# A change to a kernel

A Trainium2 kernel in Tile. Each change is traced through the code before it is run; then its result is given, and at the end why.

## The inputs

From the reference program:

~~~python
D_MODEL = 1024
BATCH = 1
SEQ = 2048
DEPTH = 1
GRID_W = 64
HEAD_DIM = 64
NA_HEADS = D_MODEL // 256
NA_WIDTH = NA_HEADS * HEAD_DIM
NA_KR_MAX = 8
NA_KC = 16
MLA_HEADS = D_MODEL // 128
MLA_NOPE = 64
MLA_ROPE = 32
MLA_V = 64
MLA_Q_RANK = 384
MLA_KV_RANK = 256
MLA_WIDTH = MLA_HEADS * MLA_V
ROPE_THETA = 10000.0
Q_BLOCK = 128
CONV_WIDTH = D_MODEL // 4
CONV_K = 3
D_MIX = NA_WIDTH + MLA_WIDTH + CONV_WIDTH
D_IN = 3 * NA_WIDTH + MLA_Q_RANK + MLA_KV_RANK + MLA_ROPE + 3 * CONV_WIDTH
OUT_GROUPS = D_MIX // HEAD_DIM
D_FF = -(-8 * D_MODEL // (3 * 256)) * 256
EPS = 1e-6
kernel_name = 'hybrid_na_mla_shortconv_encoder'
_drawn_inputs = setup_inputs
def setup_inputs(seed: int = 0) -> dict:
    key = jax.random.key(seed)
    ks = jax.random.split(key, 24)
    f32 = jnp.float32
    def dense(k, shape, fan_in, mult=1.0):
        return jax.random.normal(k, shape, f32) * (mult * fan_in ** -0.5)
    def gain(k, shape):
        return 1.0 + 0.05 * jax.random.normal(k, shape, f32)
    def small(k, shape, s):
        return s * jax.random.normal(k, shape, f32)
    L = DEPTH
    return {
        'x': jax.random.normal(ks[0], (BATCH, SEQ, D_MODEL), f32),
        'c': jax.random.normal(ks[1], (BATCH, D_MODEL), f32),
        'positions': jnp.broadcast_to(jnp.arange(SEQ, dtype=jnp.int32), (BATCH, SEQ)),
        'norm1_g': gain(ks[2], (L, D_MODEL)),
        'norm2_g': gain(ks[3], (L, D_MODEL)),
        'w_ada': dense(ks[4], (L, D_MODEL, 6 * D_MODEL), D_MODEL, 0.5),
        'b_ada': small(ks[5], (L, 6 * D_MODEL), 0.02),
        'w_in': dense(ks[6], (L, D_MODEL, D_IN), D_MODEL),
        'na_q_g': gain(ks[7], (L, HEAD_DIM)),
        'na_k_g': gain(ks[8], (L, HEAD_DIM)),
        'na_rpb': small(ks[9], (L, NA_HEADS, 2 * NA_KR_MAX - 1, 2 * NA_KC - 1), 0.05),
        'mla_q_a_g': gain(ks[10], (L, MLA_Q_RANK)),
        'mla_kv_a_g': gain(ks[11], (L, MLA_KV_RANK)),
        'mla_w_uq': dense(ks[12], (L, MLA_Q_RANK, MLA_HEADS * (MLA_NOPE + MLA_ROPE)), MLA_Q_RANK),
        'mla_w_ukv': dense(ks[13], (L, MLA_KV_RANK, MLA_HEADS * (MLA_NOPE + MLA_V)), MLA_KV_RANK),
        'mla_qn_g': gain(ks[14], (L, MLA_NOPE)),
        'mla_kn_g': gain(ks[15], (L, MLA_NOPE)),
        'mla_qr_g': gain(ks[16], (L, MLA_ROPE)),
        'mla_kr_g': gain(ks[17], (L, MLA_ROPE)),
        'conv_w': dense(ks[18], (L, CONV_K, CONV_WIDTH), CONV_K),
        'conv_b': small(ks[19], (L, CONV_WIDTH), 0.02),
        'out_norm_g': gain(ks[20], (L, D_MIX)),
        'w_out': dense(ks[21], (L, D_MIX, D_MODEL), D_MIX),
        'w_gu': dense(ks[22], (L, D_MODEL, 2 * D_FF), D_MODEL),
        'w_down': dense(ks[23], (L, D_FF, D_MODEL), D_FF),
    }
def setup_inputs(seed=0):
    import zlib
    import numpy as np
    out = dict(_drawn_inputs(seed))
    spreads = {}
    factors = {'norm1_g': 3.715,
     'norm2_g': 4.034,
     'na_q_g': 8.0,
     'na_k_g': 8.0,
     'na_rpb': 8.0,
     'mla_q_a_g': 8.0,
     'mla_kv_a_g': 5.076,
     'mla_qn_g': 8.0,
     'mla_kn_g': 8.0,
     'mla_qr_g': 8.0,
     'mla_kr_g': 8.0,
     'conv_b': 64.0,
     'out_norm_g': 4.079}
    for name, (base, spread) in spreads.items():
        noise = np.random.default_rng([zlib.crc32(name.encode()), seed]).standard_normal(out[name].shape)
        drawn = base * np.exp(spread * noise) if base else spread * noise
        out[name] = __import__('jax').numpy.asarray(drawn.astype(out[name].dtype))
    for name, factor in factors.items():
        out[name] = (out[name] * factor).astype(out[name].dtype)
    return out
~~~

## The kernel

This version passes the check below. Parts that the changes do not touch are left out, as marked.

~~~python
import math
from collections import deque
from contextlib import ExitStack
from functools import partial
import numpy as np
import concourse.bass as bass
import concourse.tile as tile
from concourse import mybir
from concourse.masks import make_identity
from concourse._compat import with_exitstack
F32 = mybir.dt.float32
F32R = mybir.dt.float32r
# ... lines 13 to 20 left out
P = 128
T = 2048
D = 1024
KD = D // P
CH = 512
NCH = T // CH
NTT = CH // P
# ... lines 28 to 30 left out
NOPE = 64
ROPE = 32
# ... lines 33 to 68 left out
def encoder_trunk(ctx: ExitStack, tc: tile.TileContext, x, cols, pos, inv, rg, ind, sel, b_ada, w_ada, w_adat, crow, w_in, w_conv3,
# ... lines 70 to 72 left out
    dma = nc.sync.dma_start
    const = ctx.enter_context(tc.tile_pool(name="const", bufs=1))
# ... lines 75 to 88 left out
    ident = const.tile([P, P], F32, name="ident")
# ... lines 90 to 100 left out
    a2 = const.tile([P, KD], F32, name="a2")
    b2 = const.tile([P, KD], F32, name="b2")
    g1b = const.tile([P, D], F32, name="g1b")
    g2b = const.tile([P, D], F32, name="g2b")
# ... lines 105 to 108 left out
    def rstd(dst, ssq, n, inv_n):
        g.tensor_scalar(dst, ssq, inv_n, EPS, ALU.mult, ALU.add)
        g.tensor_tensor(out=dst, in0=dst, in1=mh[:, 0:1].broadcast_to([P, n]), op=ALU.pow)
    with ExitStack() as c1:
        mk = lambda name, bufs, **kw: c1.enter_context(tc.tile_pool(name=name, bufs=bufs, reuse_waits="tile", **kw))
# ... lines 114 to 119 left out
        small = mk("small", 4)
# ... lines 121 to 125 left out
        ev = mk("ev", 2)
# ... lines 127 to 131 left out
            return banks["tp"].tile([P, CH], F32, name="tp")
# ... lines 133 to 156 left out
        def ada_rows(dst, c0, j):
            js = slice(j * CH, (j + 1) * CH)
            st = {}
            def load(k0):
                if k0 == 0:
                    dma(dst[:, js], b_ada[:, c0 + j * CH:c0 + (j + 1) * CH].broadcast_to([P, CH]))
                    st["acc"] = adacc.tile([P, CH], F32, name="acc")
                acc = st["acc"]
                wt = ada.tile([P, 2, CH], F32, name="wt")
                dma(wt, w_ada[k0 * P:(k0 + 2) * P, c0 + j * CH:c0 + (j + 1) * CH].rearrange("(k p) n -> p k n", p=P))
                for k in range(2):
                    ck = cact[:, k0 + k:k0 + k + 1]
                    if k0 + k == 0:
                        v.tensor_scalar(acc, wt[:, k], ck, None, ALU.mult)
                    else:
                        v.scalar_tensor_tensor(acc, wt[:, k], ck, acc, ALU.mult, ALU.add)
# ... lines 173 to 220 left out
        def split_w(raw, kk, n, eng=v):
# ... lines 222 to 238 left out
        def split_upto(n, eng=v):
# ... lines 240 to 249 left out
        side, slow, rare, ticks = deque(), deque(), deque(), [0]
# ... lines 251 to 261 left out
        def tok_major(ps, hT, nk, n, k, hi, lo):
            first, last = k == 0, k == nk - 1
# ... lines 264 to 278 left out
        def proj(hT, nk, n, before=None):
# ... lines 280 to 293 left out
        def split_scaled(tp, hi, lo, gcol, w=P):
# ... lines 295 to 298 left out
        def load_x(c, t, xt):
            xx = xp.tile([P, D], F32, name="xx")
# ... lines 301 to 315 left out
        def modulate(tp, hT, f, eng, scalar=False):
# ... lines 317 to 326 left out
        def p_cq(c, ps, then=None):
            cq = tm.tile([P, NTT, QR], F32, name="cq")
            ss = small.tile([P, NTT], F32, name="ssq")
# ... lines 330 to 335 left out
            rs = small.tile([P, NTT], F32, name="rsq")
# ... lines 337 to 340 left out
        def t_cq(c, cq, cqT):
            def flip(k):
                tp = transposes(lambda t: cq[:, t, k * P:(k + 1) * P], P)
                th = latq.tile([P, CH], F32R, name="cqh")
                tl = latq.tile([P, CH], F32R, name="cql")
                split_scaled(tp, th, tl, colt[:, C_QA + k:C_QA + k + 1])
                cqT.append((th, tl))
            side.extend(partial(flip, k) for k in range(QR // P))
        NKV = KVR + ROPE
        def p_ckv(c, hT):
            ps = proj(hT, KD, NKV)
            ckv = tm.tile([P, NTT, NKV], F32, name="ckv")
            ss = small.tile([P, 2 * NTT], F32, name="ssk")
            for t in range(NTT):
# ... lines 355 to 357 left out
                s.activation(junk[:, KVR:NKV], ckv[:, t, KVR:], AF.Square,
                             accum_out=ss[:, NTT + t:NTT + t + 1])
            rs = small.tile([P, 2 * NTT], F32, name="rsk")
# ... lines 361 to 374 left out
        def t_ckv(c, a, ckvT):
            ckv, kr = a
            csl = slice(c * CH, (c + 1) * CH)
            def flip(k):
                tp = transposes(lambda t: ckv[:, t, k * P:(k + 1) * P], P)
                th = lat.tile([P, CH], F32R, name="ckh")
                tl = lat.tile([P, CH], F32R, name="ckl")
                split_scaled(tp, th, tl, colt[:, C_KVA + k:C_KVA + k + 1])
                ckvT.append((th, tl))
# ... lines 384 to 392 left out
        def heads_norm(ps):
            qk = tm.tile([P, NTT, CH], F32, name="qk")
            ss = small.tile([P, NTT, 8], F32, name="ssn")
# ... lines 396 to 400 left out
            rs = small.tile([P, NTT, 8], F32, name="rsn")
# ... lines 402 to 409 left out
        def t_nqk(c, qk):
            csl = slice(c * CH, (c + 1) * CH)
            def flip(j):
                tp = transposes(lambda t: qk[:, t, j * P:(j + 1) * P], P)
                eh = ev.tile([P, CH], F32R, name="eh")
                el = ev.tile([P, CH], F32R, name="el")
                if j < 2:
                    tv = tp.rearrange("p (r a b) -> p a r b", a=4, b=16)
                    ehv = eh.rearrange("p (a r b) -> p a r b", a=4, b=16)
                    s.activation(ehv, tv, AF.Copy, scale=gnq)
                    tg = junkp.tile([P, CH], F32, name="hf", bufs=2)
                    v.tensor_scalar(tg.rearrange("p (a r b) -> p a r b", a=4, b=16), tv, gnq, None, ALU.mult)
                    g.tensor_tensor(out=el, in0=tg, in1=eh.bitcast(F32), op=ALU.subtract)
                else:
                    split_scaled(tp, eh, el, colt[:, C_NK:C_NK + 1])
                psl = slice((j % 2) * P, (j % 2 + 1) * P)
                dma((nqh if j < 2 else nkhd)[psl, csl], eh.bitcast(F32))
                dma((nql if j < 2 else nkld)[psl, csl], el.bitcast(F32))
# ... lines 428 to 438 left out
        def feat_major(ps, hT, k, hi, lo):
            first, last = k == 0, k == KD - 1
# ... lines 441 to 458 left out
        def conv(c, j, ps, gc=None):
            tok0 = c * CH
            ut = cv.tile([P, CH + 4], F32, name="ut")
            gb = cv.tile([P, CH + 2], F32, name="gb")
# ... lines 463 to 488 left out
        def p_uq(c, cqT, grp):
            ps = proj(cqT, QR // P, QR)
            ss = small.tile([P, 2, NTT * 4], F32, name="ssu")
# ... lines 492 to 504 left out
            rs = small.tile([P, 2, NTT * 4], F32, name="rsu")
# ... lines 506 to 521 left out
        def t_uq(c, a, grp):
            qn, qrr = a
            csl = slice(c * CH, (c + 1) * CH)
            def flip(j):
                tp = transposes(lambda t: qn[:, t, 2 * j:2 * j + 2].rearrange("p h d -> p (h d)"), P)
                eh = ev.tile([P, CH], F32R, name="eh")
                el = ev.tile([P, CH], F32R, name="el")
                split_scaled(tp, eh, el, colt[:, C_QN:C_QN + 1])
                psl = slice((grp * 2 + j) * P, (grp * 2 + j + 1) * P)
                dma(qnh[psl, csl], eh.bitcast(F32))
                dma(qnl[psl, csl], el.bitcast(F32))
# ... lines 533 to 544 left out
        def t_kn(c, kn):
            csl = slice(c * CH, (c + 1) * CH)
            def flip(j):
                tp = transposes(lambda t: kn[:, t, j * P:(j + 1) * P], P)
                eh = ev.tile([P, CH], F32R, name="eh")
                el = ev.tile([P, CH], F32R, name="el")
                split_scaled(tp, eh, el, colt[:, C_KN:C_KN + 1])
                psl = slice(j * P, (j + 1) * P)
                dma(knh[psl, csl], eh.bitcast(F32))
                dma(knl[psl, csl], el.bitcast(F32))
# ... lines 555 to 568 left out
        for c in range(NCH):
# ... lines 570 to 582 left out
            if c < NCH - 1:
                queue_w(cols_of(w_ukv, CH, CH), 2, CH)
        cb = adacc.tile([P, D], F32, name="cb")
        hT = []
        with ExitStack() as c0:
            for name, n in (("tp", 1), ("mm", 7)):
                banks[name] = c0.enter_context(tc.tile_pool(name=name + "0", bufs=n, reuse_waits="tile", space=PSUM))
            with tc.manual_schedule(engines={ET.PE, ET.Activation, ET.DVE, ET.Pool, ET.SP}):
                dma(cb, crow.broadcast_to([P, D]))
# ... lines 592 to 602 left out
                ada_cols(0, 0, wts.pop(0)[1], 1, a1, b1, C_N1)
# ... lines 604 to 606 left out
                for f in range(KD):
# ... lines 608 to 616 left out
                    if f + 1 < KD:
                        for e, wt in enumerate(wts.pop(f + 1)):
# ... lines 619 to 632 left out
        banks.update(tp=mk("ptp", 2, space=PSUM), mm=mk("pmm", 6, space=PSUM))
        rest = [lambda f=f, e=e: ada_cols(1, f, ada_load(1, f, e), e, a2, b2, C_N2)
                for f in range(KD) for e in range(2)]
        for d, c0 in ((g1b, 2 * D), (g2b, 5 * D)):
# ... lines 637 to 645 left out
        with tc.manual_schedule(engines={ET.PE, ET.SP}):
            for c in range(NCH):
                lastc = c == NCH - 1
# ... lines 649 to 655 left out
                if not lastc:
                    xn, hn = [], []
                    slow.extendleft([lambda xn=xn: scale_x(xn, stats_x(xn))]
                                    + [partial(load_x, c + 1, t, xn) for t in reversed(range(NTT))])
# ... lines 660 to 674 left out
                if c == 0:
                    rare.extend(rest)
# ... lines 677 to 681 left out
                if not lastc:
                    later(5 - len(side))
                    side.extend([partial(flip_h, xn, hn, KD)] * 5)
# ... lines 685 to 689 left out
            while rare:
                rare.popleft()()
    SC = QKD ** -0.5
    c4 = ctx.enter_context(ExitStack())
    mk4 = lambda name, bufs, **kw: c4.enter_context(tc.tile_pool(name=name, bufs=bufs, reuse_waits="tile", **kw))
    with ExitStack() as c3:
        mk3 = lambda name, bufs, **kw: c3.enter_context(tc.tile_pool(name=name, bufs=bufs, reuse_waits="tile", **kw))
# ... lines 697 to 699 left out
        def load_head(h):
# ... lines 701 to 706 left out
            ns, rs = slice(h * NOPE, (h + 1) * NOPE), slice(h * ROPE, (h + 1) * ROPE)
            dma(qh[:NOPE].bitcast(F32), qnh[ns])
            dma(qh[NOPE:QKD].bitcast(F32), qrh[rs])
# ... lines 710 to 712 left out
            dma(ql[NOPE:].bitcast(F32), qrl[rs])
# ... lines 714 to 722 left out
            ps = pmx.tile([P, 2, CH], F32, name="ps")
# ... lines 724 to 729 left out
        mla = [(h, qc) for h in range(MH) for qc in range(NCH)]
        mxs = {}
        with ExitStack() as c2:
            mk = lambda name, bufs, **kw: c2.enter_context(tc.tile_pool(name=name, bufs=bufs, reuse_waits="tile", **kw))
# ... lines 734 to 743 left out
            bias, nqs, vts, ots = {}, {}, {}, {}
# ... lines 745 to 751 left out
            def load_unit(r, cg):
                r0, nr = RWIN[r]
                c0, wc = CWIN[cg]
                nq = nqp.tile([P, NAH, P], F32R, name="nq")
                for e in range(2):
                    dma(nq[e * HD:(e + 1) * HD].bitcast(F32), heads_of((nqh, nql)[e], r * CH + cg * P, P))
                nqs[(r, cg)] = nq
# ... lines 759 to 763 left out
                vts[(r, cg)] = vt
                load_bias((RCAT[r], CCAT[cg]))
            def load_bias(key):
                if key not in bias:
# ... lines 768 to 770 left out
                    bias[key] = bt
            def scores(r, cg, h):
                r0, nr = RWIN[r]
                c0, wc = CWIN[cg]
                nkeys = nr * wc
                sp = pss.tile([P, CH], F32, name="sp")
                qs = nqs[(r, cg)][:, h]
# ... lines 778 to 780 left out
                sb = nw.tile([P, 480], F32, name="sb", bufs=5)
                mx = nsm.tile([P, 1], F32, name="mx")
                v.tensor_tensor_reduce(sb[:, :nkeys], sp[:, :nkeys], bias[(RCAT[r], CCAT[cg])][:, h], -1.0, 3.0e38, ALU.add, ALU.min, mx)
                pr = sb
                sm = nsm.tile([P, 1], F32, name="sm")
                s.activation(pr[:, :nkeys], sb[:, :nkeys], AF.Exp, scale=-1.0, bias=mx, accum_out=sm)
# ... lines 787 to 790 left out
            def kts(r, cg):
                nr, wc = RWIN[r][1], CWIN[cg][1]
                return [(i * wc, min(4, nr - i) * wc) for i in range(0, nr, 4)]
            def flip(r, cg, h, pr):
                kt = kts(r, cg)
                tp = pst.tile([P, CH], F32, name="tp")
                for j, (o, n) in enumerate(kt):
                    pe.transpose(out=tp[:n, j * P:(j + 1) * P], in_=pr[:, o:o + n], identity=ident)
                pt = nw.tile([P, 4, P], F32, name="pt", bufs=4)
                n0 = kt[0][1]
                nf = sum(1 for _, n in kt if n == n0)
                s.activation(pt[:n0, :nf], tp[:n0, :nf * P].rearrange("p (j q) -> p j q", q=P), AF.Copy)
                if nf < len(kt):
                    n = kt[-1][1]
                    s.activation(pt[:n, nf], tp[:n, nf * P:(nf + 1) * P], AF.Copy)
                return pt
            def values(r, cg, hp, pair):
                kt = kts(r, cg)
                op = pso.tile([P, CH], F32, name="op")
                for j, (o, n) in enumerate(kt):
                    for e, pt in enumerate(pair):
                        h = 2 * hp + e
                        pe.matmul(op[e * HD:(e + 1) * HD, :P], vts[(r, cg)][:n, j, h * HD:(h + 1) * HD], pt[:n, j],
                                  start=j == 0, stop=j == len(kt) - 1, skip_group_check=True)
                if cg == 0:
                    ots[hp] = nop.tile([P, CH], F32, name=f"ot{hp}")
                s.activation(ots[hp].rearrange("p (r q) -> p r q", q=GW)[:, :, cg * 16:(cg + 1) * 16],
                             op[:, :P].rearrange("p (r q) -> p r q", q=16), AF.Copy)
                if cg == 3:
                    dma(mixT[hp * P:(hp + 1) * P, r * CH:(r + 1) * CH], ots[hp])
            units = [(r, cg, h) for r in range(4) for cg in range(4) for h in range(NAH)]
            prs, pts = {}, {}
            S1, S2 = 3, 5
            M0 = len(units) - 22
            NKA = (len(raws) - 18, len(raws) - 4)
            with tc.manual_schedule(engines={ET.SP}):
                with tc.high_priority():
                    for c in range(NCH):
# ... lines 829 to 838 left out
                for i in range(len(units) + S2):
# ... lines 840 to 844 left out
                    if i < len(units):
                        r, cg, h = units[i]
                        with tc.issue_after(last_store[0].ins):
                            if h == 1 and 12 <= i + 4 < len(units):
                                load_unit(*units[i + 4][:2])
                            if (r, h) == (0, 0) and 1 <= cg < 3:
                                load_keys(1, cg + 1)
                            if (r, cg, h) == (2, 0, 0):
                                load_head(0)
                        prs[i] = scores(*units[i])
                    if 0 <= i - S1 < len(units):
                        pts[i - S1] = flip(*units[i - S1], prs.pop(i - S1))
                    w = i - S2
                    if 0 <= w < len(units) and w % 2:
                        r, cg, h = units[w]
                        values(r, cg, h // 2, (pts.pop(w - 1), pts.pop(w)))
                hds.append(mk3("hdb", 1, side="right"))
# ... lines 862 to 864 left out
        small = mk4("small3", 4)
        t2 = mk4("t2", 6)
        dwr = mk4("dwr", 4)
        c5 = ctx.enter_context(ExitStack())
        sqp = c5.enter_context(tc.tile_pool(name="sqp", bufs=1, reuse_waits="tile"))
        egp = c5.enter_context(tc.tile_pool(name="egp", bufs=2, reuse_waits="tile"))
        acp = c5.enter_context(tc.tile_pool(name="acp", bufs=2, reuse_waits="tile"))
# ... lines 872 to 877 left out
        def tmp(dt=F32):
            return t2.tile([P, CH], dt, name="t2")
# ... lines 880 to 884 left out
        for hf in range(2):
            it = tmp()
# ... lines 887 to 893 left out
        def wd_combos():
# ... lines 895 to 897 left out
            def load(k):
                for e, t in enumerate(blocks(k)):
                    r0 = (e // 2) * hr + k * P
                    dma(t, w_down[r0:r0 + P, (e % 2) * CH:(e % 2 + 1) * CH])
            load(0)
            for k in range(NFF // 2):
                if k + 1 < NFF // 2:
                    load(k + 1)
                b11, b12, b21, b22 = blocks(k)
                for i, (o, x0, x1) in enumerate(((b11, b12, b11), (b12, b22, b12), (b22, b22, b11), (b21, b21, b22))):
                    yield
                    g.tensor_tensor(out=o, in0=x0, in1=x1, op=ALU.subtract)
                    r0 = (0, 2, 1, 3)[i] * hr + k * P
                    dma(wdt[r0:r0 + P, :], o)
        def mix_in(c, pool, bank, res, adders, per, bper):
# ... lines 913 to 918 left out
            def load(f0):
                f1 = f0 + 2
                dma(mh_[:, f0:f1].bitcast(F32), halves(mixT[f0 * P:f1 * P, csl]))
            load(0)
            load(6)
            st = bank()
            raws, sqs = {}, []
            order = (0, 1, 6, 7, 2, 3, 4, 5)
            def stats():
                for e in range(4):
                    f, sq = sqs.pop(0)
                    pe.matmul(st[e * 32:e * 32 + 16], indf[:, f * 16:(f + 1) * 16], sq, start=f in order[:4],
                              stop=f in order[4:], skip_group_check=True)
            for i, f in enumerate(order):
                raw = mh_[:, f].bitcast(F32)
                raws[f] = raw
                sq = tmp()
                if c > 1:
                    g.tensor_tensor(out=sq, in0=raw, in1=raw, op=ALU.mult)
                else:
                    s.activation(sq, raw, AF.Square)
                sqs.append((f, sq))
                if i in (1, 3):
                    load(order[i + 3])
                if i % per == per - 1:
                    yield
                if i == 5:
                    stats()
            yield
            stats()
            yield
            v2 = tmp()
# ... lines 951 to 953 left out
            r2 = tmp()
            s.activation(r2[:16], e2, AF.Exp, scale=-0.5)
            yield
            w2 = tmp()
# ... lines 958 to 961 left out
            v.tensor_tensor(out=rhl[32:], in0=e2, in1=rhl[:16].bitcast(F32), op=ALU.subtract)
            yield
            yield
            for f in range(KD):
                if f % bper == 0:
                    yield
                ps = bank()
                pe.matmul(ps, selr[:, f * P:(f + 1) * P], rhl, start=True, stop=True)
                vv = tmp()
                v.scalar_tensor_tensor(vv, raws[f], colt[:, C_ON + f:C_ON + f + 1], ps, ALU.mult, ALU.mult)
                s.activation(mh_[:, f], vv, AF.Copy)
                adders[f % 2].tensor_tensor(out=ml_[:, f], in0=vv, in1=mh_[:, f].bitcast(F32), op=ALU.subtract)
            res.extend((mh_[:, f], ml_[:, f]) for f in range(KD))
        NP = T // P // 2
        def gather_max(u):
            m4 = mxp.tile([P, NTT], F32, name="m4")
            v.reduce_max(m4, mxs.pop(u), axis=AX.X)
            return m4
        def put_max(u, m4):
# ... lines 981 to 983 left out
            pe.transpose(out=tp[:NTT, :P], in_=m4, identity=ident)
# ... lines 985 to 993 left out
        def finish(u, tl):
            h, qc = u
            qsl = slice(qc * CH, (qc + 1) * CH)
            o = mo.tile([P, CH], F32, name="o", bufs=2)
# ... lines 998 to 1005 left out
        def sums(u, tl, stage):
# ... lines 1007 to 1015 left out
            elif stage == 2:
                tl["al"] = mo.tile([P, CH], F32R, name="al")
                g.tensor_tensor(out=tl["al"], in0=acc[:, 0], in1=tl["ah"].bitcast(F32), op=ALU.subtract)
# ... lines 1019 to 1022 left out
            else:
                s2 = ms.tile([1, CH], F32, name="s2")
                s.activation(s2, tl["sp"][:1], AF.Square, scale=math.sqrt(EPS))
                dma(s2d[h:h + 1, qc * CH:(qc + 1) * CH], s2)
# ... lines 1027 to 1037 left out
        def weights(u, kp, st, tl):
            p = pw.tile([P, 2, CH], F32, name="p32")
            s.activation(p, st, AF.Exp, scale=SC)
# ... lines 1041 to 1053 left out
        with tc.manual_schedule(engines={ET.PE, ET.Activation, ET.DVE, ET.Pool}):
            for n in range(0, nslots + 6, 2):
# ... lines 1056 to 1087 left out
                if u:
# ... lines 1089 to 1094 left out
                    if kp == 2 and m4 is not None:
# ... lines 1096 to 1101 left out
                if prev:
                    for stage, at in enumerate((0, 2, 2, 4, 4)):
                        if kp == at:
                            sums(prev, state[prev], stage)
                            if stage == 4:
                                last_acc = state[prev]["acc"]
                                del state[prev]
                if ui == len(mla) - 3 and kp == NP - 2:
                    mT = []
                    spare = pmx.tile([P, 2, CH], F32, name="ps")
                    nbank = iter(range(2 * KD))
                    side = mix_in(0, lambda n: tTa.tile([P, KD, CH], F32R, name=n), lambda: spare[:, next(nbank) % 2], mT, (v, g), 2, 1)
                    next(side)
                if tail and u:
                    next(side, None)
                if ui == len(mla) - 2 and kp == 0:
                    next(side)
                if ui == len(mla) - 1 and kp == 2 and u:
                    pre = [dw_load(w_out, 0, k0, KD, 0) for k0 in (0, 2)]
            for _ in side:
                pass
    PAIRS = NCH // 2
# ... lines 1124 to 1139 stand in the diff
        units.extend((len(stream) - 1, e) for e in range(n))
    def unit_split(raw, e):
        raw, kk = raw
        w = wsp.tile([P, 2, CH], F32R, name="whl")
        s.activation(w[:, 0], raw[:, e], AF.Copy)
        v.tensor_tensor(out=w[:, 1], in0=raw[:, e], in1=w[:, 0].bitcast(F32), op=ALU.subtract)
        return w
    ORDER = ("B11", "T2", "B21", "T3", "T1", "T4", "B22")
    LEFT = ("A11", "S2", "A12", "S3", "S1", "A22", "S4")
    def gate_load(f, u):
        raws = []
        for kh in range(2):
            raw = dwr.tile([P, KH, 2 * P], F32, name="draw")
            for j in range(2):
                c0 = u * FF + (j * NK + f) * P
                dma(raw[:, :, j * P:(j + 1) * P],
                    w_gu[kh * KH * P:(kh + 1) * KH * P, c0:c0 + P].rearrange("(k p) n -> p k n", p=P))
            raws.append(raw)
        return {"raw": raws}
    def gate_prep(st, e):
# ... lines 1160 to 1162 left out
        def comb(out, a, b, op):
            t = t2.tile([P, KH, P], F32, name="t2")
            g.tensor_tensor(out=t, in0=a, in1=b, op=op)
            st[out] = t
        if name == "T2":
            comb("T1", blocks["B12"], blocks["B11"], ALU.subtract)
            comb("T2", blocks["B22"], st["T1"], ALU.subtract)
        elif name == "T3":
            comb("T3", blocks["B22"], blocks["B12"], ALU.subtract)
        elif name == "T4":
            comb("T4", blocks["B21"], st["T2"], ALU.subtract)
        src = blocks.get(name)
        if src is None:
            src = st[name]
        w = wsp.tile([P, 2, KH, P], F32R, name="whl")
        s.activation(w[:, 0], src, AF.Copy)
        v.tensor_tensor(out=w[:, 1], in0=src, in1=w[:, 0].bitcast(F32), op=ALU.subtract)
# ... lines 1180 to 1185 left out
    for c in range(NCH):
        for half in range(2):
            for k0 in range(0, KD, 2):
                item(1, partial(dw_load, w_out, 0, k0, KD, half * CH), unit_split, 2)
    for p in range(PAIRS):
        for f in range(NK):
            if f or p:
                for u in range(2):
                    item(2, partial(gate_load, f, u), gate_prep, 7)
            else:
                for u in range(2):
                    item(2, partial(gate_load, f, u), gate_prep, 0)
                i = len(stream) - 2
                units.extend((i + u, e) for es in (range(3), range(3, 7)) for u in range(2) for e in es)
        for op, name in zip(LEFT, ORDER):
            w, r0, c0 = down_rows(name)
            for k0 in range(0, NK, 2):
                item(1, partial(dw_load, actd, act_row(p, op), k0, NK, 0), unit_split, 0)
                item(1, partial(dw_load, w, r0, k0, NK, c0), unit_split, 0)
                i = len(stream)
                units.extend((i - 2 + k, e) for e in range(min(2, NK - k0)) for k in range(2))
    taken = [0]
    AHEAD = 3
    def unit_next():
# ... lines 1210 to 1217 left out
        while len(loaded) < min(j, len(stream)):
            loaded.append(stream[len(loaded)][1]())
        while len(done) < min(i + 4, len(units)):
# ... lines 1221 to 1223 left out
            done.append(stream[k][2](loaded[k], e))
        return done[i]
    def step(side, n=1):
# ... lines 1227 to 1233 left out
    def three(ps, th, tl, wh, wl, first, last):
        pe.matmul(ps, th, wh, start=first, stop=False, skip_group_check=True)
        pe.matmul(ps, th, wl, start=False, stop=False, skip_group_check=True)
        pe.matmul(ps, tl, wh, start=False, stop=last, skip_group_check=True)
    pending = []
    def stores():
        while pending:
            dma(*pending.pop(0))
    def tokens(c, t):
        return slice(c * CH + t * P, c * CH + (t + 1) * P)
    def last_sums(acc, u):
        yield
        sp = bank()
        for e in range(2):
            pe.matmul(sp[:1], ones_f[:, 0:1], acc[:, e], start=e == 0, stop=e == 1)
        t = tmp()
        s.activation(t[:1], sp[:1], AF.Square, scale=math.sqrt(EPS))
        dma(s2d[u[0]:u[0] + 1, u[1] * CH:(u[1] + 1) * CH], t[:1])
    def out_proj(c, lhs, side, x1=None):
        for half in range(2):
            hs = slice(half * CH, (half + 1) * CH)
            ps = [bank() for _ in range(NTT)]
            xs = []
            for k in range(KD):
                w = unit_next()
                if k == 2:
                    stores()
                if k == 3:
                    for t in range(NTT):
                        xx = xsp.tile([P, CH], F32, name="xs") if x1 is None else x1[:, t, hs]
                        dma(xx, x[tokens(c, t), hs])
                        xs.append(xx)
                th, tl = lhs[k]
                for t in range(NTT):
                    sl = slice(t * P, (t + 1) * P)
# ... lines 1269 to 1279 stand in the diff
        yield
        ss = small.tile([P, NTT, 2], F32, name="ss3")
        for t in range(NTT):
            for hf in range(2):
                s.activation(tmp(), x1[:, t, hf * CH:(hf + 1) * CH], AF.Square, accum_out=ss[:, t, hf:hf + 1])
            if t % 2:
                yield
        s1 = small.tile([P, NTT], F32, name="s13")
        v.reduce_sum(s1, ss, axis=AX.X)
        rs = small.tile([P, NTT], F32, name="rs3")
        rstd(rs, s1, NTT, 1.0 / D)
        yield
        for t in range(NTT):
            v.tensor_scalar(x1[:, t], x1[:, t], rs[:, t:t + 1], None, ALU.mult)
        yield
        yield
        for f in range(KD):
            yield
            tp = bank()
            for t in range(NTT):
# ... lines 1300 to 1324 stand in the diff
    def hi_lo(S, op):
        if op not in S:
            name = PLACE[op]
            S[op] = (tTa if name in ("th", "tl") else blk).tile([P, 2, KH, CH], F32R, name=name)
        return S[op]
    def put(S, op, k, src):
# ... lines 1331 to 1337 stand in the diff
            yield
            t = tmp()
# ... lines 1340 to 1365 stand in the diff
            if k % 2:
                yield
        for k in range(KH):
            put(S, "S4", k, s4[k])
            if k % 2:
                yield
    def operands(p, S):
        for k in range(KH):
            a = []
            for i in range(2):
                for j in range(2):
                    t = tmp()
                    f, c = j * KH + k, 2 * p + i
                    dma(t, h2d[f * P:(f + 1) * P, c * CH:(c + 1) * CH])
                    a.append(t)
            a11, a12, a21, a22 = a
            for _ in range(4):
                yield
            put(S, "A11", k, a11)
            put(S, "A12", k, a12)
            yield
            put(S, "A22", k, a22)
            g.tensor_tensor(out=a22, in0=a21, in1=a22, op=ALU.add)
            yield
            put(S, "S1", k, a22)
            g.tensor_tensor(out=a21, in0=a11, in1=a21, op=ALU.subtract)
            yield
            put(S, "S3", k, a21)
            g.tensor_tensor(out=a22, in0=a22, in1=a11, op=ALU.subtract)
            yield
            put(S, "S2", k, a22)
            g.tensor_tensor(out=a12, in0=a12, in1=a22, op=ALU.subtract)
            yield
            put(S, "S4", k, a12)
            for _ in range(4):
                yield
    def gate_set(S, after, side, lead):
        def prod(ps, op, first):
            w = unit_next()
            d = hi_lo(S, op)
            for k in range(KH):
                th, tl = d[:, 0, k], d[:, 1, k]
                pe.matmul(ps, w[:, 0, k], th, start=first and k == 0, stop=False, skip_group_check=True)
                pe.matmul(ps, w[:, 0, k], tl, start=False, stop=False, skip_group_check=True)
                pe.matmul(ps, w[:, 1, k], th, start=False, stop=k == KH - 1, skip_group_check=True)
        a = bank()
        prod(a, "A11", True)
        if lead:
            step(side, 2)
        p1 = ev.tile([P, CH], F32, name="ev")
        s.activation(p1, a, AF.Copy)
        b = bank()
        prod(b, "S2", True)
        u2 = ev.tile([P, CH], F32, name="ev")
        v.tensor_tensor(out=u2, in0=p1, in1=b, op=ALU.add)
        step(side, 2 if lead else 1)
        prod(a, "A12", False)
# ... lines 1423 to 1425 left out
        yield
        prod(b, "S3", False)
        u3 = ev.tile([P, CH], F32, name="ev")
        v.tensor_tensor(out=u3, in0=p1, in1=b, op=ALU.add)
        step(side)
        c = bank()
        prod(c, "S1", True)
        v.tensor_tensor(out=u3, in0=u3, in1=c, op=ALU.add)
        after(1, 1, u3)
        prod(b, "A22", False)
        v.tensor_tensor(out=p1, in0=p1, in1=b, op=ALU.add)
        after(1, 0, p1)
        step(side)
        prod(c, "S4", False)
        v.tensor_tensor(out=u2, in0=u2, in1=c, op=ALU.add)
        after(0, 1, u2)
    def gate_up(p, f, S, side):
        gates, outs = {}, {}
        def gate(i, j, t):
            if (i, j) == (0, 0):
                gates[i, j] = ev.tile([P, CH], F32, name="ev")
# ... lines 1447 to 1453 left out
        sets = [gate_set(S, gate, side, f + p == 0), gate_set(S, up, side, f + p == 0)]
        if f + p == 0:
            next(sets[0])
            next(sets[1])
            drain(early)
# ... lines 1459 to 1461 left out
        for _ in sets[1]:
            pass
        a11, a12, a21, a22 = outs[0, 0], outs[0, 1], outs[1, 0], outs[1, 1]
        def out(op, t):
            r0 = act_row(p, op) + f * P
            pending.append((actd[r0:r0 + P, :], t))
        def comb(op, x0, x1, kind, eng):
            t = xsp.tile([P, CH], F32, name="xs")
            eng.tensor_tensor(out=t, in0=x0, in1=x1, op=kind)
            out(op, t)
            return t
        out("A11", a11)
        out("A22", a22)
        comb("S3", a11, a21, ALU.subtract, v)
        t = comb("S1", a21, a22, ALU.add, g)
        t = comb("S2", t, a11, ALU.subtract, v)
        out("A12", a12)
        comb("S4", a12, t, ALU.subtract, v)
    def down(p, side):
        pool = {n: [dnp.tile([P, CH], F32, name=f"{n}{t}") for t in range(NTT)] for n in ("p1", "u2", "u3")}
# ... lines 1482 to 1489 stand in the diff
                    continue
                ks = ((k - 1, *held), (k, a, w)) if end and k == NK - 1 else ((k, a, w),)
                for t in range(NTT):
# ... lines 1493 to 1501 stand in the diff
                        dma(xx, x1d[tokens(2 * p + i, t), j * CH:(j + 1) * CH])
                        xs.append(xx)
                        if (i, j) == (0, 1):
# ... lines 1505 to 1542 stand in the diff
        def mix(c):
            mTs[c] = []
            alloc = lambda n: (tTa if c % 2 == 0 else blk).tile([P, KD, CH], F32R, name=n if c % 2 == 0 else f"m{'hl'.index(n[1])}")
            return mix_in(c, alloc, bank, mTs[c], (v, g), 2, 2)
        S = {}
        x1a = block("q0").rearrange("p (t h) n -> p t (h n)", h=2)
        out_proj(0, mTs[0], [last_sums(last_acc, mla[-1]), mix(1)], x1a)
        x1b = block("q1").rearrange("p (t h) n -> p t (h n)", h=2)
        h0 = block("q2")
# ... lines 1552 to 1575 stand in the diff
            dma(ap, {"mixT": mixT, "s2d": s2d}[name])
def _bias_tables(rpb):
    rows = T // GW
    outs = []
    for rc in range(3):
        rgi = (0, 1, 3)[rc]
        for cc in range(3):
            cgi = (0, 1, 3)[cc]
            r0, nr = RWIN[rgi]
            c0, wc = CWIN[cgi]
            rq = np.arange(8)[:, None, None, None] + 8 * rgi
            cq = np.arange(16)[None, :, None, None] + 16 * cgi
            rk = np.arange(nr)[None, None, :, None] + r0
            ck = np.arange(wc)[None, None, None, :] + c0
            rs = np.clip(rq - 4, 0, rows - 8)
            cs = np.clip(cq - 8, 0, GW - 16)
            ok = (rk >= rs) & (rk < rs + 8) & (ck >= cs) & (ck < cs + 16)
            dr = np.clip(rk - rq + 7, 0, 14)
            dc = np.clip(ck - cq + 15, 0, 30)
            ok, dr, dc = np.broadcast_arrays(ok, dr, dc)
            t = np.where(ok[None], rpb[:, dr, dc], np.float32(NEG)).astype(rpb.dtype)
            outs.append(t.reshape(rpb.shape[0], 128, nr * wc).transpose(1, 0, 2).reshape(128, -1))
# ... lines 1598 to 1604 left out
def _layout(i):
# ... lines 1606 to 1612 left out
    return {
# ... lines 1614 to 1622 left out
        "w_adat": np.ascontiguousarray(np.concatenate([z["w_ada"][0][:, :2 * D], z["w_ada"][0][:, 3 * D:5 * D]], axis=1).T),
        "crow": z["c"],
        "w_in": z["w_in"][0][:, :1440],
        "w_conv3": z["w_in"][0][:, 1440:].reshape(D, 3, 2, P).transpose(0, 2, 1, 3).reshape(D, 6 * P),
# ... lines 1627 to 1633 left out
def kernel(**inputs):
# ... lines 1635 to 1638 left out
    for name, a in _layout(inputs).items():
        a = np.ascontiguousarray(a)
        arrays[f"in_{name}"] = a
        args.append(nc.dram_tensor(f"in_{name}", a.shape, mybir.dt.from_np(a.dtype), kind="ExternalInput").ap())
    o = nc.dram_tensor("out_0", (T, D), F32, kind="ExternalOutput").ap()
# ... lines 1644 to 1646 left out
    return r.results[0]["out_0"].reshape(1, T, D)
~~~

## The check

Each version is built for the chip and then run in the instruction-level simulator with its race detector on. The run must end, and the outputs must be finite and agree with the reference within bounds. A version can fail by a data race, a semaphore race, a deadlock, NaN or inf, wrong values, a read of memory that it has not written, or a refusal by the build. The simulator fills memory that was never written with NaN and refuses most reads of bytes that still belong to an earlier tile. Tile gives a tile its slot at its first write; tiles of one tag take their slots in the order in which the code first writes them, while other ready work may be reordered; a deadlock over slots is found when the kernel is built.

## Change 1, to the kernel above

~~~diff
--- before.py
+++ after.py
@@ -1124,16 +1124,16 @@
     KH = KD // 2
     NK = NFF // 2
     mq = lambda name, bufs, **kw: c4.enter_context(tc.tile_pool(name=name, bufs=bufs, reuse_waits="tile", side="right", **kw))
-    blk = mq("blk", 1)
     wsp = mq("wsp", 6)
     xsp = mq("xs", 4)
+    blk = mq("blk", 1)
     bankp = mk4("bank", 8, space=PSUM)
     bank = lambda: bankp.tile([P, CH], F32, name="bk")
     x1d = scratch([T, D], "x1d")
     h2d = scratch([D, T], "h2d")
     actd = scratch([PAIRS * 7 * NK * P, CH], "actd")
-    ss2 = small.tile([P, 2 * NTT, 2], F32, name="ss2", bufs=1)
-    rs2 = small.tile([P, 2 * NTT], F32, name="rs2", bufs=1)
+    ss2 = small.tile([P, NTT, 2], F32, name="ss2", bufs=1)
+    rs2 = small.tile([P, NTT], F32, name="rs2", bufs=1)
     stream, loaded, units, done = [], list(pre), [], []
     def item(raws, load, prep, n):
         stream.append((raws, load, prep))
@@ -1269,11 +1269,11 @@
                     three(ps[t], th[:, sl], tl[:, sl], w[:, 0], w[:, 1], k == 0, k == KD - 1)
                 step(side)
             for t in range(NTT):
-                eg = egp.tile([P, CH], F32, name="eg")
+                eg = tmp() if c == NCH - 1 else egp.tile([P, CH], F32, name="eg")
                 v.tensor_tensor(out=eg, in0=ps[t], in1=g1b[:, hs], op=ALU.mult)
                 g.tensor_tensor(out=xs[t], in0=xs[t], in1=eg, op=ALU.add)
-                if x1 is None:
-                    s.activation(eg, xs[t], AF.Square, accum_out=ss2[:, (c - 2) * NTT + t, half:half + 1])
+                if c == 2:
+                    s.activation(eg, xs[t], AF.Square, accum_out=ss2[:, t, half:half + 1])
                 pending.append((x1d[tokens(c, t), hs], xs[t]))
         drain(side)
     def norm2(x1, h):
@@ -1300,25 +1300,45 @@
                 pe.transpose(out=tp[:, t * P:(t + 1) * P], in_=x1[:, t, f * P:(f + 1) * P], identity=ident)
             s.activation(h[:, f], tp, AF.Identity, scale=a2[:, f:f + 1], bias=b2[:, f:f + 1])
     def norm2_later():
-        s1 = small.tile([P, 2 * NTT], F32, name="s12", bufs=1)
+        s1 = small.tile([P, NTT], F32, name="s12", bufs=1)
         v.reduce_sum(s1, ss2, axis=AX.X)
-        rstd(rs2, s1, 2 * NTT, 1.0 / D)
+        rstd(rs2, s1, NTT, 1.0 / D)
+        def load(i, half):
+            xa = n2.tile([P, CH], F32, name="xa")
+            dma(xa, x1d[tokens(2, i), half * CH:(half + 1) * CH])
+            return xa
+        def flip(i, half, xa):
+            tp = bank()
+            for j in range(KH):
+                pe.transpose(out=tp[:, j * P:(j + 1) * P], in_=xa[:, j * P:(j + 1) * P], identity=ident)
+            h = n2.tile([P, KH, P], F32, name="h2")
+            for j in range(KH):
+                f = half * KH + j
+                s.activation(h[:, j], tp[:, j * P:(j + 1) * P], AF.Identity, scale=a2[:, f:f + 1], bias=b2[:, f:f + 1])
+            return h
         for i in range(2 * NTT):
+            if i < NTT:
+                rs = rs2[:, i:i + 1]
+            else:
+                ss = small.tile([P, 2], F32, name="ss4")
+                rs = small.tile([P, 1], F32, name="rs4")
+                for half in range(2):
+                    xa = load(i, half)
+                    yield
+                    s.activation(bank(), xa, AF.Square, accum_out=ss[:, half:half + 1])
+                s1 = small.tile([P, 1], F32, name="s14")
+                v.tensor_tensor(out=s1, in0=ss[:, 0:1], in1=ss[:, 1:2], op=ALU.add)
+                rstd(rs, s1, 1, 1.0 / D)
+                yield
             for half in range(2):
-                xa = n2.tile([P, CH], F32, name="n2")
-                dma(xa, x1d[tokens(2, i), half * CH:(half + 1) * CH])
+                xa = load(i, half)
                 yield
-                v.tensor_scalar(xa, xa, rs2[:, i:i + 1], None, ALU.mult)
+                v.tensor_scalar(xa, xa, rs, None, ALU.mult)
+                if i < NTT:
+                    yield
+                h = flip(i, half, xa)
                 yield
-                tp = bank()
-                for j in range(KH):
-                    pe.transpose(out=tp[:, j * P:(j + 1) * P], in_=xa[:, j * P:(j + 1) * P], identity=ident)
-                h = n2.tile([P, KH, P], F32, name="n2")
-                for j in range(KH):
-                    f = half * KH + j
-                    s.activation(h[:, j], tp[:, j * P:(j + 1) * P], AF.Identity, scale=a2[:, f:f + 1], bias=b2[:, f:f + 1])
-                pending.append((h2d[half * CH:(half + 1) * CH, tokens(2, i)].rearrange("(j p) n -> p j n", p=P), h))
-                yield
+                dma(h2d[half * CH:(half + 1) * CH, tokens(2, i)].rearrange("(j p) n -> p j n", p=P), h)
     PLACE = {"A11": "th", "S2": "tl", "A12": "q1", "S3": "m0", "S1": "m1", "A22": "q0", "S4": "q2"}
     def block(name):
         return blk.tile([P, KD, CH], F32, name=name)
@@ -1331,7 +1351,7 @@
         d = hi_lo(S, op)
         s.activation(d[:, 0, k], src, AF.Copy)
         v.tensor_tensor(out=d[:, 1, k], in0=src, in1=d[:, 0, k].bitcast(F32), op=ALU.subtract)
-    def first_early(S, h0, h1):
+    def first_early(S, s4, h0, h1):
         for k in range(KH):
             put(S, "A11", k, h0[:, k])
             put(S, "A12", k, h0[:, KH + k])
@@ -1340,26 +1360,23 @@
             g.tensor_tensor(out=t, in0=h1[:, k], in1=h1[:, KH + k], op=ALU.add)
             g.tensor_tensor(out=t, in0=t, in1=h0[:, k], op=ALU.subtract)
             put(S, "S2", k, t)
+            s4.append(ev.tile([P, CH], F32, name="ev"))
+            g.tensor_tensor(out=s4[k], in0=h0[:, KH + k], in1=t, op=ALU.subtract)
             yield
-    def first_late(S, h0, h1):
+    def first_late(S, s4, h0, h1):
         for k in range(KH):
             t = tmp()
-            g.tensor_tensor(out=t, in0=h0[:, k], in1=h1[:, k], op=ALU.subtract)
+            (g if k % 2 else v).tensor_tensor(out=t, in0=h0[:, k], in1=h1[:, k], op=ALU.subtract)
             put(S, "S3", k, t)
             yield
-        a22, s4 = [], []
-        s2 = hi_lo(S, "S2").bitcast(F32)
+        a22 = []
         for k in range(KH):
             t = tmp()
-            g.tensor_tensor(out=t, in0=h1[:, k], in1=h1[:, KH + k], op=ALU.add)
+            (g if k % 2 else v).tensor_tensor(out=t, in0=h1[:, k], in1=h1[:, KH + k], op=ALU.add)
             put(S, "S1", k, t)
             t = xsp.tile([P, CH], F32, name="xs")
             s.activation(t, h1[:, KH + k], AF.Copy)
             a22.append(t)
-            t = ev.tile([P, CH], F32, name="ev")
-            g.tensor_tensor(out=t, in0=h0[:, KH + k], in1=s2[:, 0, k], op=ALU.subtract)
-            g.tensor_tensor(out=t, in0=t, in1=s2[:, 1, k], op=ALU.subtract)
-            s4.append(t)
             yield
         for k in range(KH):
             put(S, "A22", k, a22[k])
@@ -1482,8 +1499,11 @@
         p1, u2, u3 = pool["p1"], pool["u2"], pool["u3"]
         four = lambda: [bank() for _ in range(NTT)]
         xs = []
+        jobs = deque()
         def prod(ps, first, at=None, end=False):
             for k in range(NK):
+                if jobs and k:
+                    jobs.popleft()()
                 a, w = unit_next(), unit_next()
                 if end and k == NK - 2:
                     held = a, w
@@ -1493,9 +1513,9 @@
                     sl = slice(t * P, (t + 1) * P)
                     for kk, a, w in ks:
                         three(ps[t], a[:, 0, sl], a[:, 1, sl], w[:, 0], w[:, 1], first and kk == 0, kk == NK - 1)
-                if k == 4:
+                if k == (1 if ps is a else 6):
                     stores()
-                if k == 7 and at:
+                if k == 8 and at:
                     i, j = at
                     for t in range(NTT):
                         xx = xsp.tile([P, CH], F32, name="xs")
@@ -1505,38 +1525,37 @@
                             v.tensor_tensor(out=u2[t], in0=u2[t], in1=g2b[:, CH:], op=ALU.mult)
                             g.tensor_tensor(out=xx, in0=xx, in1=u2[t], op=ALU.add)
                 step(side)
-        def add(dst, x0, ps):
-            for t in range(NTT):
+        def put_out(t, i, j, e, src, eng):
+            v.tensor_tensor(out=e[t], in0=src[t], in1=g2b[:, j * CH:(j + 1) * CH], op=ALU.mult)
+            xx = xs.pop(0)
+            eng.tensor_tensor(out=xx, in0=xx, in1=e[t], op=ALU.add)
+            pending.append((out[tokens(2 * p + i, t), j * CH:(j + 1) * CH], xx))
+        def leave(dst, x0, ps, i=None, j=None):
+            def one(t):
                 v.tensor_tensor(out=dst[t], in0=x0[t], in1=ps[t], op=ALU.add)
-        def put_out(i, j, src):
-            gb = g2b[:, j * CH:(j + 1) * CH]
-            for t in range(NTT):
-                e = u3[t] if src is a else u2[t] if src is c else src[t]
-                v.tensor_tensor(out=e, in0=src[t], in1=gb, op=ALU.mult)
-                xx = xs.pop(0)
-                (v if src is c and t % 2 else g).tensor_tensor(out=xx, in0=xx, in1=e, op=ALU.add)
-                pending.append((out[tokens(2 * p + i, t), j * CH:(j + 1) * CH], xx))
-        c = None
+                if i is not None:
+                    put_out(t, i, j, dst, dst, g)
+            jobs.extend(partial(one, t) for t in range(NTT))
+        last = p == PAIRS - 1
         a = four()
         prod(a, True)
         for t in range(NTT):
             s.activation(p1[t], a[t], AF.Copy)
         b = four()
         prod(b, True)
-        add(u2, p1, b)
+        leave(u2, p1, b)
         prod(a, False, (0, 0))
-        put_out(0, 0, a)
+        jobs.extend(partial(put_out, t, 0, 0, u3, a, g) for t in range(NTT))
         prod(b, False)
-        add(u3, p1, b)
+        leave(u3, p1, b)
         c = four()
         prod(c, True, (1, 1))
-        add(u3, u3, c)
-        put_out(1, 1, u3)
+        leave(u3, u3, c, 1, 1)
         prod(b, False, (1, 0))
-        add(p1, p1, b)
-        put_out(1, 0, p1)
-        prod(c, False, (0, 1), p == PAIRS - 1)
-        put_out(0, 1, c)
+        leave(p1, p1, b, 1, 0)
+        prod(c, False, (0, 1), last)
+        for t in range(NTT):
+            put_out(t, 0, 1, u2, c, v if last and t % 2 else g)
         drain(side)
     with tc.manual_schedule(engines={ET.PE, ET.SP}):
         mTs = {0: mT}
@@ -1552,24 +1571,23 @@
         out_proj(1, mTs[1], [norm2(x1a, h0), mix(2)], x1b)
         h1 = block("q0")
         out_proj(2, mTs[2], [norm2(x1b, h1), mix(3)])
-        out_proj(3, mTs[3], [first_early(S, h0, h1)])
+        s4 = []
         c5.close()
         for p in range(PAIRS):
             with ExitStack() as cg:
                 ev = cg.enter_context(tc.tile_pool(name=f"ev{p}", bufs=10, reuse_waits="tile"))
-                side = []
+                side, early = [], []
                 if p == 0:
-                    n2 = cg.enter_context(tc.tile_pool(name="n2", bufs=2, reuse_waits="tile"))
-                    side = [norm2_later()]
-                    early = [first_late(S, h0, h1)]
+                    n2 = cg.enter_context(tc.tile_pool(name="n2", bufs=1, reuse_waits="tile"))
+                    out_proj(3, mTs[3], [first_early(S, s4, h0, h1)])
+                    side, early = [norm2_later()], [first_late(S, s4, h0, h1)]
                 for f in range(NK):
                     gate_up(p, f, S, early if f + p == 0 else side)
                 drain(side)
             with ExitStack() as cd:
                 dnp = cd.enter_context(tc.tile_pool(name=f"dn{p}", bufs=1, reuse_waits="tile"))
-                last = p == PAIRS - 1
                 S = {}
-                down(p, [] if last else [operands(p + 1, S)])
+                down(p, [] if p == PAIRS - 1 else [operands(p + 1, S)])
                 stores()
     if dbg:
         for name, ap in dbg.items():
~~~

### Trace

1. Hunks in order.
- `blk` is opened after `wsp` and `xs`. `ss2` and `rs2` halve to one chunk.
- `out_proj`: `eg` comes from `tmp()` for chunk 3, and squares are taken only for `c == 2`.
- `norm2_later`: new `load`/`flip`, tags `xa`/`h2` with `n2` bufs 1, and chunk-3 sums recomputed from `x1d`. `h2d` is stored directly.
- `first_early`/`first_late`: `s4` is made early, in `ev`.
- `down`: evacuations become `jobs`; `stores()` moves to `k == (1 if ps is a else 6)`; `x1d` loads move to k 8.
- Main block: `out_proj(3)` runs after `c5.close()`, inside the `ev0` and `n2` scope.

2. Space: `n2` held two 2 KiB slots of one tag. It now holds one `xa` and one `h2` of 2 KiB each, so 4 KiB either way. The `blk` move reorders pools without growth, and `ss2` shrinks, while the new tags `ss4`, `rs4` and `s14` add a few small slots to `small3`.

3. Does `out_proj(3)` touch a pool that `c5` closed? Only `eg` came from `egp` there, and `eg = tmp() if c == NCH - 1` takes `t2` for c = 3. The side is `first_early`, which uses `tmp`, `ev`, `tTa` and `blk`. `mix(3)`, `norm2` and `last_sums` ended at the `drain(side)` of earlier calls.

4. `ss2` indices: for c = 2, `ss2[:, t, half:half + 1]` fills t 0..3 and both halves, i.e. all 8 columns, before `reduce_sum` gives 4 values. For i < 4, `rs2[:, i:i+1]` is in range. For i = 4..7, `tokens(2, i)` is chunk 3, and `ss4`, `s14`, `rs4` are each written before their first read. `rstd(rs, s1, 1, ...)` broadcasts to one column.

5. `s.activation(bank(), xa, AF.Square, accum_out=...)` writes fp32 to PSUM from ScalarE. The Trainium skill's PSUM page allows 4-byte ScalarE writes. The tile has no reader, so its bank is released after that write.

6. `n2` with one slot: the SP order is load, (transposes), store of `h`, next load. The next `xa` load waits for transposes already emitted; the `h2` store waits for activations already emitted. No wait points forward. `drain(side)` ends `norm2_later` before `down(0)` starts `operands`, so every `h2d` row is stored before it is read.

7. `ev`, 10 slots: four `s4` tiles previously came in `first_late`, during the drain after both sets reached their yield. They now come earlier but live to the same point, where `first_late` puts S4. At that point the two sets hold `p1` and `u2` each, plus gates, as before, so the peak is unchanged. The value is h0's upper half minus `t`, with `t` being S2; this equals the old hi/lo subtraction more directly.

8. `jobs` in `down`, NK = 11 (D_FF 2816, NFF 22). Four jobs pop at k = 1..4 of the next product.
- `leave(u2, p1, b)` runs during `prod(a, False)`, before `prod(b, False)` accumulates on b.
- `put_out` of a runs during `prod(b, False)`, using u3 as scratch; `leave(u3, p1, b)` follows during `prod(c, True)`.
- `leave(u3, u3, c, 1, 1)` runs during `prod(b, False, (1, 0))`, before `prod(c, False)`.
- `leave(p1, p1, b, 1, 0)` runs during the last product.
Each reader of a bank is emitted before the next writer of it.

9. `xs` slots: outputs become pending by k = 4, are stored at k = 6, and the new `xsp` loads come at k = 8. With 4 slots each load finds its store earlier on SP. With `end`, the `continue` is at k = 9, past k = 6 and 8.

10. Does `k == (1 if ps is a else 6)` mean what it appears to? In `prod`, `a, w = unit_next(), unit_next()` and `for kk, a, w in ks` assign `a`, so `a` is local to `prod`. It names an operand tile, never the list `ps`. The test is always false, so `stores()` runs at k = 6 in the first product too. It ran at k = 4 before.

11. What is pending then? The last `gate_up` (f = 10) ends by appending seven `actd` stores. Between there and `down` stand only `drain(side)` and pool exits, with no `stores()` in the printed lines. So row block 10 of A11 reaches DRAM only by the stores at k = 6 of `prod(a, True)`.

12. When is that row block loaded? Down items alternate actd and w, two blocks per item except at k0 = 10, where each holds one: k0 = 0 gives items 0 and 1, k0 = 10 gives items 10 and 11. Each k takes two units; k = 6 takes units 12 (item 6) and 13 (item 7). `done` runs to `i + 4` entries, so unit 16 (item 8) is already prepared. `loaded` runs to `j`, whose lines are left out; `AHEAD = 3` and four `dwr` slots are printed. Three items past item 7 is item 10. Three past item 8 would be item 11. Either reading loads item 10 in `unit_next` at k = 6 or earlier, ahead of that trip's `stores()`. Only a `j` that counts item 7 within the three would stop at item 9 and be safe. At the old k = 4 (units 8 and 9, item 5; prepared to item 6), even the longer reading stops at item 9, so the old position was safe.

13. Consequence: the SP load of A11 rows for f = 10 is traced before their store. Dependencies follow program order, so the store waits on the load as a write-after-read. For p = 0 those `actd` bytes have never been written and hold NaN. Nothing is unordered, so no race is reported. A later product's operands lie past k = 6 of the first, so they are stored in time.

14. Weighing: all other places close. The one fault is the shadowed `a`, certain as a fact; its harm depends on the unseen `j`, though most readings of `AHEAD` make it bite. The forecast is NaN from unwritten `actd` rows in the first `down`, with a pass left possible if the look-ahead is one item shorter.

Verdict before the run: it produces NaN or inf (chance of passing: 36 in 100).

### Result

The version produced NaN or inf.

~~~text
NonfiniteError: actd_13775 has 65536 nan elements, 100%
~~~

## Trying a fix

Steps 10 to 13 found this fault: `ps is a` in `prod` compares against the local operand `a`. The 65536 NaN elements of `actd_13775` are 128 x 512, exactly one unstored row block. A test on `first` restores the early store, since skipped products have nothing pending.

~~~diff
--- before.py
+++ after.py
@@ -1514,5 +1514,5 @@
                     for kk, a, w in ks:
                         three(ps[t], a[:, 0, sl], a[:, 1, sl], w[:, 0], w[:, 1], first and kk == 0, kk == NK - 1)
-                if k == (1 if ps is a else 6):
+                if k == (1 if first else 6):
                     stores()
                 if k == 8 and at:
~~~

`prod(a, True)` now stores the seven pending tiles at k = 1, when the look-ahead likely reaches no further than item 7, well short of item 10. The products of `b` and `c` with `first` true have nothing pending at k = 1 or 6, and output stores stay at k = 6, before the `xsp` loads at k = 8. No slot or tile is added. A fault in the later products of `down`, hidden by the NaN, remains the main risk. Chance of passing: 89 in 100.

The patched version passed the check.

The run confirms that the patched version passes, which bears out the cause; the patched version was not run on a chip. The patch cures the fault and gives up nothing: `jobs` and the output stores at k = 6 stay. In the other products with `first` true nothing is pending at either position. That the look-ahead reaches no further than item 7 at k = 1 was a guess at left-out lines, marked as likely. No other printed place needs mending.

## Why change 1 failed

The rule comes from settled behaviour of Tile and from the code: program order is kept between a load and a store of the same bytes, so a load traced before the store that should feed it reads the older bytes. A deferred store must be issued before the look-ahead reaches its rows. Before the change the stores at `k == 4` came, by step 12's count, before item 10 was loaded. A chip would be harmed too: the load would read whatever DRAM held (not run).

The trace in hindsight. The forecast was right. Steps 10 to 13 decided it. Step 7 misplaces the old `s4` tiles: for f + p == 0 `gate_up` hands `early` to both sets, so their `step(side, 2)` calls would advance `first_late` and make those tiles before `drain(early)`, not during it (the body of `step` is left out). Step 6's SP order leaves out the two loads for the squares of each chunk-3 token tile, after which the next `xa` load waits for a Square activation and not for transposes; that activation too is already emitted, so its conclusion holds. Step 12 rested on the left-out lines that set `j`; the failing result and the pass of the patched version together support its reading that item 10 was loaded before the stores. Step 7's peak in `ev` also leaned on left-out lines; the build accepted it. That the NaN reaches p1 and the outputs (step 13) is not shown, since the message stops at `actd`.

To carry over. When a change moves a deferred store behind a condition, check what each name in that condition is bound to inside the nested function, and count whether the look-ahead loads reach the stored block before the new position.
